# A change to a kernel

A Trainium2 kernel in raw Bass. Each change is traced through the code before it is run; then its result is given, and at the end why.

## The inputs

From the reference program:

~~~python
D_MODEL = 1024
BATCH = 1
SEQ = 256
DEPTH = 2
N_MIXERS = 2
N_LAYERS_A = (DEPTH + 1) // 2
N_LAYERS_B = DEPTH // 2
A_HEADS = 4
A_QK_DIM = D_MODEL // (2 * A_HEADS)
A_V_DIM = D_MODEL // A_HEADS
A_CHUNK = 128
A_HQ = A_HEADS * A_QK_DIM
A_HV = A_HEADS * A_V_DIM
A_IN_COLS = 2 * A_HQ + 2 * A_HV + 2 * A_HEADS
B_HEADS = 8
B_HEAD_DIM = D_MODEL // (2 * B_HEADS)
B_V_DIM = 2 * B_HEAD_DIM
B_ROT_DIM = B_HEAD_DIM // 4
ROPE_THETA = 500000.0
Q_BLOCK = 128
B_IN_COLS = 3 * D_MODEL
N_EXPERTS = 16
N_GROUPS = 4
EXPERTS_PER_GROUP = N_EXPERTS // N_GROUPS
TOP_K = 2
D_EXPERT = 512
MOE_BLOCK = 128
EPS = 1e-6
RW_HEADS = 8
RW_HEAD = 64
RW_DIM = RW_HEADS * RW_HEAD
RW_LORA_W = 64
RW_LORA_A = 64
RW_LORA_G = 128
RW_SPLITS = [RW_DIM, 2 * RW_DIM, 3 * RW_DIM, 3 * RW_DIM + RW_LORA_W,
             3 * RW_DIM + RW_LORA_W + RW_LORA_A]
SG_GROUPS = 4
SG_CHUNK = 128
SG_GROUP_DIM = 128
SG_DIM = SG_GROUPS * SG_GROUP_DIM
AB_IN_DIM = AB_SHIFT_DIM + 2 * SG_DIM
MLA_HEADS = 16
def setup_inputs(seed=0):
    out = dict(first_inputs(seed))
    for name, value in second_inputs(seed + 1).items():
        if name != "x":
            out[name + "_2"] = value
    return out
def setup_inputs(seed=0):
    import zlib
    import numpy as np
    out = dict(_drawn_inputs(seed))
    spreads = {}
    factors = {'a_h_norm': 3.146,
     'b_q_norm': 5.425,
     'b_k_norm': 7.773,
     'b_lam_k1': 2.699,
     'b_lam_k2': 3.351,
     'b_o_norm': 3.678,
     'rw_w2_2': 8.0,
     'rw_a0_2': 2.877,
     'rw_k_k_2': 8.0,
     'rw_k_a_2': 4.887,
     'rw_gn_g_2': 8.0,
     'rw_gn_b_2': 7.707,
     'sg_ln_g_2': 8.0,
     'sg_ln_b_2': 8.0,
     'sg_b_2': 2.749,
     'mla_q_norm_2': 8.0,
     'mla_kv_norm_2': 8.0,
     'moe_b_group_2': 8.0,
     'moe_b_expert_2': 8.0}
    for name, (base, spread) in spreads.items():
        noise = np.random.default_rng([zlib.crc32(name.encode()), seed]).standard_normal(out[name].shape)
        drawn = base * np.exp(spread * noise) if base else spread * noise
        out[name] = jnp.asarray(drawn.astype(out[name].dtype))
    for name, factor in factors.items():
        out[name] = (out[name] * factor).astype(out[name].dtype)
    return out
~~~

## The kernel

This version passes the check below. Parts that the changes do not touch are left out, as marked.

~~~python
from contextlib import ExitStack, contextmanager
import math
import numpy as np
import concourse.bass as bass
from concourse import mybir
F32 = mybir.dt.float32
I32 = mybir.dt.int32
ALU = mybir.AluOpType
ACT = mybir.ActivationFunctionType
AX_X = mybir.AxisListType.X
P = 128
D = 1024
KT = D // P
S = 256
TT = S // P
RING = 6
# ... lines 17 to 31 left out
FIXED = 2
# ... lines 33 to 109 left out
def stage(nc, tag, names):
    names = names.split()
    first = STAGE_SEM0 if STAGE_SEMS[0] != STAGE_SEM0 else STAGE_SEM_END - len(names)
    STAGE_SEMS[0] = first
    with ExitStack() as held:
        sems = [held.enter_context(nc.semaphore(f"{tag}_{n}", num=first + i)) for i, n in enumerate(names)]
        with nc.Block() as block:
            yield (block, *sems)
        nc.gpsimd.sem_clear(range(first, first + len(names)))
# ... lines 119 to 139 left out
class Chip:
    def __init__(self, nc, t, ctx, cnames):
        self.nc, self.t = nc, t
        def sb(name, shape, dt=F32):
            return ctx.enter_context(nc.sbuf_tensor(name, shape, dt))
        self.ring = sb("ring", [P, RING, SLOT])
        self.X = sb("X", [P, KT, S])
        self.H = sb("H", [P, KT, S])
        self.big = sb("scratch", [P, NBUF * BUF])
        self.B = [self.big[:, i * BUF:(i + 1) * BUF] for i in range(NBUF)]
        self.PS = ctx.enter_context(nc.psum_tensor("PS", [P, 8, BANK], F32))
# ... lines 151 to 162 left out
        self.ones = sb("ones", [P, P])
# ... lines 164 to 166 left out
        self.slot_loaded = [ctx.enter_context(nc.semaphore(f"slot_loaded{i}")) for i in range(RING)]
        self.slot_free = [ctx.enter_context(nc.semaphore(f"slot_free{i}")) for i in range(RING)]
# ... lines 169 to 179 left out
        at, _ = VCOL[name]
# ... lines 181 to 188 left out
    def unit(self, u):
        _, a, b = self.plan[u].shape
        return self.ring[:, u % RING, 0:a * b].rearrange("p (a b) -> p a b", b=b)
# ... lines 192 to 203 left out
        _, a, b = x.shape
# ... lines 205 to 209 left out
    def catch_up(self, sp, most=RING):
# ... lines 211 to 226 left out
TOTAL_BANK = 5
class Total:
    def __init__(self, values, acc, squares=None):
        self.values, self.acc, self.squares = values, acc, squares
def project(C, tag, tiles, units, evict, on="act", nb=4, loads=(), late={}, late_evict=None,
            vector=None, vector_end=None, scalar_at={}, tensor_at={}, tensor_end=None, vector_at={}, tensor_step=None, total=None, refills=None):
    nc = C.nc
    u0 = C.used
    last_of = {}
    for i, (u, _, _, _) in enumerate(tiles):
        if u is not None:
            last_of[u] = i
    with stage(nc, tag, "chain summed evicted late_evicted aside reply landed squared added") as (
            block, chain, summed, evicted, late_evicted, aside, reply, landed, squared, added):
        @block.sync
        def _(sp):
            for dst, src in loads:
                sp.dma_start(dst, src).then_inc(landed, 16)
            C.catch_up(sp)
            if refills is None:
                C.refill(sp, u0, units)
            else:
                for v in refills:
                    C.load(sp, v)
            if loads:
                sp.wait_ge(landed, 16 * len(loads))
        def gone(eng, i):
            if i in late:
                eng.wait_ge(late_evicted, sum(j in late for j in range(i + 1)))
            else:
                eng.wait_ge(evicted, sum(j not in late for j in range(i + 1)))
        @block.tensor
        def _(pe):
            seen = -1
            for i, (u, pairs, M, N) in enumerate(tiles):
# ... lines 262 to 266 left out
                if i >= nb:
                    gone(pe, i - nb)
                if late.get(i) is not None:
                    gone(pe, late[i]) if late[i] >= 0 else pe.wait_ge(aside, -late[i])
                for k, (lhsT, rhs) in enumerate(pairs):
# ... lines 272 to 275 left out
                    for x, w in enumerate(sides):
                        last = nc.tensor.matmul(C.PS[m * x:m * x + m, i % nb, 0:N], w, rhs,
                                                start=(k == 0), stop=(k == len(pairs) - 1))
                last.then_inc(summed, 1)
# ... lines 280 to 287 stand in the diff
                if i in vector_at:
                    vector_at[i](eng, link, aside, reply)
                if i in scalar_at:
                    scalar_at[i](eng, aside, evicted)
# ... lines 292 to 294 left out
                if u is not None and last_of[u] == i:
                    eng.sem_inc(C.freed(u0 + u), 1)
# ... lines 297 to 301 left out
            def _(act):
                evictions(act)
        else:
            @block.vector
            def _(dve):
                evictions(dve)
        if total is not None:
            if total.squares is not None:
                @block.scalar
                def _(act):
                    for i in range(len(tiles)):
                        act.wait_ge(evicted, i + 1)
                        nc.scalar.activation(total.squares[:, i, :], total.values[:, i, :], ACT.Square).then_inc(squared, 1)
# ... lines 315 to 321 stand in the diff
                    nc.gpsimd.tensor_tensor(total.acc, v[:, 0, :] if i == 1 else total.acc, v[:, i, :], ALU.add).then_inc(added, 1)
        if late or vector:
            @block.vector
            def _(dve):
                link = linker(dve, chain)
                if vector:
                    vector(dve, link, evicted, aside, reply, landed)
                for i in sorted(late):
                    dve.wait_ge(summed, i + 1)
                    late_evict(link, i, C.PS[0:tiles[i][2], i % nb, 0:tiles[i][3]]).then_inc(late_evicted, 1)
                if vector_end:
                    vector_end(dve, link, evicted)
    C.used += units
def cm_tiles(C, u, x, cols=None, m=P, kt=KT, at=0):
    w = C.unit(C.used + u)
    cols = cols or w.shape[2] - at
    return [(u, [(w[:, k, at + j * m:at + (j + 1) * m], x[:, k, :]) for k in range(kt)], m, S)
            for j in range(cols // m)]
def tm_tiles(C, u, x, kt=KT, cols=slice(None)):
    w = C.unit(C.used + u)
# ... lines 342 to 348 stand in the diff
    x = src if center is None else v(center)
    gb = min(2, groups)
    banks = groups // gb
    by_root = floor is not None
    step = 2
    steps = per * gb // step
    with stage(nc, tag, "chain made mean_sum centered squared square_sum logged root scaled landed normed logits") as (
            block, chain, made, mean_sum, centered, squared, square_sum, logged, root, scaled, landed, normed, logits):
        view = lambda b0: C.PS[:, b0:b0 + banks, :].rearrange("p b (h t) -> p (b h) t", t=S)
        sums, means = view(0), view(4)
# ... lines 359 to 364 stand in the diff
                for dst, s in loads:
                    sp.dma_start(dst, s).then_inc(landed, 16)
                C.catch_up(sp, 2)
                for i in ahead:
                    C.load_spare(sp, i)
                if loads:
                    sp.wait_ge(landed, 16 * len(loads))
        @block.vector
        def _(dve):
            link = linker(dve, chain)
            if before is not None:
                for j in range(groups * per):
                    before(j).then_inc(made, 1)
# ... lines 378 to 405 left out
        def _(act):
# ... lines 407 to 416 left out
            for b in range(banks):
                o, total = out[:, b * gb:b * gb + gb, :], sums[:, b * gb:b * gb + gb, :]
# ... lines 419 to 421 left out
                nc.scalar.activation(o, total, ACT.Sqrt if by_root else ACT.Ln, scale=1.0 / n, **bias).then_inc(
# ... lines 423 to 428 left out
            if affine is not None:
                dst, _, bias = affine
                for k in range(per):
                    act.wait_ge(scaled, k + 1)
                    nc.scalar.activation(dst[:, k, :], dst[:, k, :], ACT.Identity, bias=bias[:, k:k + 1]).then_inc(normed, 1)
# ... lines 434 to 441 left out
        def _(pe):
# ... lines 443 to 451 left out
            if fill_mid is not None:
                fill_mid(pe)
            for b in range(banks if have != "squares" else 0):
                for g in range(b * gb, b * gb + gb):
                    for j in range(per):
                        tile = g * per + j
                        if tile % step == 0:
                            pe.wait_ge(squared, tile // step + 1)
                        last = nc.tensor.matmul(sums[:, g, :], mat, sq[:, tile, :],
                                                start=(j == 0), stop=(j == per - 1))
                last.then_inc(square_sum, 1)
# ... lines 463 to 468 stand in the diff
                for k in range(KT):
                    g = k % router.groups
                    pe.wait_ge(normed, k + 1)
                    last = nc.tensor.matmul(C.PS[w * g:w * g + w, LOGIT_BANK, 0:S], router.weights(C, k, w), affine[0][:, k, :],
                                            start=(k == g), stop=(k + router.groups >= KT))
# ... lines 474 to 486 left out
def modulated_norm(C, tag, gain, shift, scale, loads=(), before=None, ahead=(), router=None, have=None):
    nc = C.nc
    a = C.small[:, 0:KT]
    r = C.B[1][:, 0:S]
    def setup(link):
        link(nc.vector.tensor_scalar(a, scale, 1.0, None, ALU.add))
# ... lines 493 to 501 stand in the diff
    w = C.unit(at)
    for k in range(2):
        for g in range(4):
# ... lines 505 to 507 left out
def ada_fold(C, dve, link, at, acc):
    C.loaded(dve, at)
    w = C.unit(at)
    for k in range(KT):
        c = C.small[:, 8 + k:9 + k]
        last = C.nc.vector.tensor_scalar(acc, w[:, k, :], c, None, ALU.mult) if k == 0 else \
            C.nc.vector.scalar_tensor_tensor(acc, w[:, k, :], c, acc, ALU.mult, ALU.add)
# ... lines 515 to 519 left out
        last = C.nc.tensor.matmul(C.PS[:, bank, at + j:at + j + 1], fold[:, j * P:(j + 1) * P], C.ones[:, 0:1],
                                  start=True, stop=True)
# ... lines 522 to 526 left out
def begin(C):
# ... lines 528 to 534 left out
    with stage(nc, "begin", names) as (block, chain, small_in, x_in, cleared, silu, windowed, squared, square_sum, logged,
                                       root, scaled, summed, taken, turned, modulated):
        @block.sync
        def _(sp):
            for dst, s in first:
                sp.dma_start(dst, s).then_inc(small_in, 16)
            C.load(sp, 0)
            sp.dma_start(C.X[:, :, :], t["x_T"]).then_inc(x_in, 16)
            C.load(sp, 1)
            for u in range(2, RING):
                C.loaded(sp, u - 2)
                C.load(sp, u)
                if u == FIRST:
                    for dst, s in later:
                        sp.dma_start(dst, s).then_inc(C.later_in, 16)
            C.later = 16 * len(later)
            C.pending = list(range(RING, RING + FIRST))
        @block.scalar
        def _(act):
            act.wait_ge(small_in, 16 * len(first))
            nc.scalar.activation(C.small[:, 8:16], C.v("c", 0, 8), ACT.Silu).then_inc(silu, 1)
            table(C, LOG_EXP)
            act.wait_ge(x_in, 16)
            for j in range(0, KT, 2):
                nc.scalar.activation(SQ[:, j:j + 2, :], C.X[:, j:j + 2, :], ACT.Square).then_inc(squared, 1)
            act.wait_ge(square_sum, 1)
            act.wait_ge(cleared, 3)
            nc.scalar.activation(r, C.PS[:, 0, 0:S], ACT.Ln, scale=1.0 / D, bias=C.small[:, EPS_COL:EPS_COL + 1]).then_inc(logged, 1)
            act.wait_ge(logged, 1)
            nc.scalar.activation(r, r, ACT.Exp, scale=-0.5).then_inc(root, 1)
            act.wait_ge(summed, 1)
            nc.scalar.copy(rows, C.PS[:, ADA_BANK, :]).then_inc(taken, 1)
            act.wait_ge(modulated, 1)
            for k in range(0, KT, 2):
                nc.scalar.activation(C.H[:, k, :], C.H[:, k, :], ACT.Identity, scale=a[:, k:k + 1], bias=shift[:, k:k + 1])
        @block.tensor
        def _(pe):
            pe.wait_ge(windowed, 2)
            for u in range(FIRST):
                if u == 2:
                    for j in range(KT):
                        if j % 2 == 0:
                            pe.wait_ge(squared, j // 2 + 1)
                        last = nc.tensor.matmul(C.PS[:, 0, 0:S], C.ones[:, :], SQ[:, j, :], start=(j == 0), stop=(j == KT - 1))
                    last.then_inc(square_sum, 1)
                ada_unit(C, pe, u, u, FIRST - 1)
            nc.tensor.transpose(C.PS[:, 2, 0:P], C.ident[:, :], C.ident[:, :]).then_inc(summed, 1)
            pe.wait_ge(taken, 1)
            for j in range(4):
                last = nc.tensor.transpose(C.PS[:, 1, j * P:(j + 1) * P], rows[:, j * P:(j + 1) * P], C.ident[:, :])
            last.then_inc(turned, 1)
# ... lines 586 to 620 left out
class Filler:
    def __init__(self, C, tiles, slots, kept):
        self.C, self.tiles, self.slots, self.kept = C, tiles, slots, kept
# ... lines 624 to 626 left out
    def fill(self, pe, made, taken):
        self.slot += 1
        upto = KT * len(self.tiles) * self.slot // self.slots
        while self.at < upto:
            t, k = divmod(self.at, KT)
            u, pairs, _ = self.tiles[t]
# ... lines 633 to 652 left out
def attention(C, tag, items, scale, causal, maps, scores, values, combine, buf, mask, fill=(), fill_loads=(), kept=None):
# ... lines 654 to 657 left out
    E = [buf[:, i * W:(i + 1) * W].rearrange("p (m k) -> p m k", m=maps) for i in range(4)]
# ... lines 659 to 665 left out
    ahead = len(first)
    bank = lambda i, w0, w1: C.PS[:, first[i % ahead]:first[i % ahead] + maps, w0:w1]
    filler = Filler(C, fill, 3 * n, kept)
    with stage(nc, tag, "chain scored limit expd probs transposed probs_T pv_done out fill_made fill_taken") as (
# ... lines 670 to 672 left out
            def _(sp):
                for v in fill_loads:
                    C.load(sp, v)
        @block.tensor
        def _(pe):
# ... lines 678 to 680 left out
            for i in range(n + 4):
                if i < n:
# ... lines 683 to 685 left out
                    for m in range(maps):
                        pairs = scores(h, m, qb, nks[i])
# ... lines 688 to 780 left out
class MemoryValues:
    BANKS = (4, 5, 2)
    def __init__(self, C, units, mem):
        self.C, self.units, self.mem = C, units, mem
# ... lines 785 to 787 left out
    def fill(self, pe, n):
        C, M = self.C, self.C.unit(self.mem)
# ... lines 790 to 802 left out
        C = self.C
# ... lines 804 to 819 left out
def mlstm(C):
# ... lines 821 to 833 left out
    tiles = cm_tiles(C, at[0], C.H) + cm_tiles(C, at[1], C.H) + tm_tiles(C, at[2], C.H) + tm_tiles(C, at[3], C.H) \
# ... lines 835 to 906 left out
        def _(act):
            nc.scalar.copy(rows, C.PS[:, ADA_BANK, :]).then_inc(rows_taken, 1)
            table(C, LOG_EXP)
            act.wait_ge(abs_z, 1)
            nc.scalar.activation(tmp, tmp, ACT.Exp, scale=-1.0).then_inc(log1p, 1)
            act.wait_ge(log1p, 1)
            nc.scalar.activation(tmp, tmp, ACT.Ln, bias=1.0).then_inc(log1p, 1)
            act.wait_ge(u_ready, 2)
            nc.scalar.activation(emt, emt, ACT.Exp)
        @block.tensor
        def _(pe):
            pe.wait_ge(rows_taken, 1)
            for j in range(4):
                last = nc.tensor.transpose(C.PS[:, 1, j * P:(j + 1) * P], rows[:, j * P:(j + 1) * P], C.ident[:, :])
            last.then_inc(rows_T, 1)
            keys(pe, 0, 8)
            pe.wait_ge(u_ready, 1)
            for tt in range(TT):
                last = nc.tensor.transpose(C.PS[:, 0, 4 * tt:4 * tt + 4], u[:, tt * P:(tt + 1) * P], C.ident[0:4, 0:4])
            last.then_inc(u_T, 1)
            keys(pe, 8, 6)
# ... lines 928 to 935 left out
    with stage(nc, "ml_mix", names) as (block, chain, bcast, scored, lowered, expd, weighted, summed, abs_den, divided, gated,
                                        squared, square_sum, logged, root, keys_out):
        @block.tensor
        def _(pe):
# ... lines 940 to 955 left out
            def squares(h):
# ... lines 957 to 1010 left out
        def _(pool):
            for h in range(4):
                pool.wait_ge(divided, h + 1)
                w = slice(2 * h, 2 * h + 2)
                nc.gpsimd.tensor_tensor(O[:, w, :], O[:, w, :], NUM[:, w, :], ALU.mult).then_inc(gated, 1)
# ... lines 1016 to 1044 left out
    C.pending = [mem_at + RING, x0 + RING]
# ... lines 1046 to 1071 left out
def diff_attention(C):
# ... lines 1073 to 1083 left out
    tiles = sum([cm_tiles(C, u, C.H) for u in at[0:4]], []) + tm_tiles(C, at[4], C.H) + tm_tiles(C, at[5], C.H)
# ... lines 1085 to 1096 left out
    half = float(np.nextafter(np.float32(math.pi), np.float32(0)))
# ... lines 1098 to 1123 left out
    for n, (X, gain) in enumerate(((Q, C.v("b_q_norm")), (K_, C.v("b_k_norm")))):
# ... lines 1125 to 1128 left out
    with ExitStack() as held:
        squared, square_sum, logged, root, normed, scaled, turned, roped, folded, added_up = (
            held.enter_context(nc.semaphore(f"da_{n}")) for n in (
# ... lines 1132 to 1207 left out
class EarlyKeys:
    BANKS = (5, 6, 5)
    def __init__(self, C):
        self.C, self.unit, self.at = C, C.used, 0
# ... lines 1212 to 1214 left out
    def fill(self, pe, n):
        C = self.C
# ... lines 1217 to 1231 left out
def mla(C, early):
# ... lines 1233 to 1246 left out
    T = C.B[8][:, 1024:2048].rearrange("p (n h t) -> p n h t", n=2, h=2)
    SQ = C.B[4][:, 0:1024]
    C.used += 1
    u0 = C.used
    tiles = cm_tiles(C, 0, C.X) + [(None, [(WK[:, k, :], C.X[:, k, :]) for k in range(KT)], P, S)]
# ... lines 1252 to 1277 left out
    both = tiles3(C.B[5], 0, 4)
    norm(C, "mla_n", both, 2, 2, C.ones[:, :], 256, EPS_COL, SQ, R, post,
         fill=(lambda pe: early.fill(pe, 8), lambda act: early.take(act, nc.scalar.copy, 2)))
    wkv = C.unit(C.used + 1)
    tiles = [(None, [(WQ[:, k, h, :], CQ[:, k, :]) for k in range(2)], P, S) for h in range(16)]
# ... lines 1283 to 1312 left out
    fill = [(k0, [early.product(k, 3) for k in range(KT)], XK[:, 3, :])]
# ... lines 1314 to 1322 left out
    T = tiles3(C.B[0])
    project(C, "mla_out", cm_tiles(C, 0, O) + cm_tiles(C, 1, O), 2, add_alpha(C, T), on="dve")
    return T
def cross_attention(C, tag, src, gain, bias, begun=None):
# ... lines 1327 to 1330 left out
        M, K_, V = tiles3(C.late), [C.H[:, j, :] for j in range(KT)], C.B[5].rearrange("p (t v) -> p t v", t=TT)
        units = 3
        tiles = cm_tiles(C, -4, M)[2:4] + tm_tiles(C, 0, M)
# ... lines 1334 to 1336 left out
        M, V = C.unit(begun.mem), begun.keep()
        K_ = [tiles3(b, 0, 4)[:, j, :] for b in (C.late, C.B[2]) for j in range(4)]
        units = 6
        tiles = tm_tiles(C, 1, M)[1:] + cm_tiles(C, 3, M)
# ... lines 1341 to 1347 left out
    means, squares = C.PS[:, 4, 0:S], C.PS[:, 5, 0:S]
    with ExitStack() as held:
        mean_sum, centered, squared, square_sum, logged, root, scaled, normed = (
            held.enter_context(nc.semaphore(f"{tag}_ln_{n}")) for n in (
# ... lines 1352 to 1396 left out
    T = tiles3(C.B[0])
    at = {}
    if not made:
        C.pending = list(range(begun.mem + RING, C.used + RING))
        at = dict(vector_at={0: lambda dve, link, aside, reply: dve.sem_inc(C.freed(begun.mem), 1)})
    project(C, tag + "out", cm_tiles(C, 0, O) + cm_tiles(C, 1, O), 2, add_alpha(C, T), on="dve",
            total=Total(T, C.B[1][:, 0:S]), **at)
# ... lines 1404 to 1406 left out
        self.E, self.cap = E, CAP
        self.wide = 4 if E == 16 else 3
        self.first_wide = E == 16
        self.htok = C.B[6].rearrange("p (t d) -> p t d", t=TT)
# ... lines 1411 to 1413 left out
        self.yg = b[:, 1024:2048]
# ... lines 1415 to 1436 left out
        self.htok = M.htok
# ... lines 1438 to 1462 left out
def route(C, tag, M, X, hier, ahead, sources):
    nc = C.nc
    E, G = M.E, 4
    per = E // G
    router = ROUTER2 if hier else ROUTER1
# ... lines 1468 to 1478 left out
    pair = take(24)
# ... lines 1480 to 1485 left out
    n, u0 = E - FIXED, C.used
# ... lines 1487 to 1490 left out
    with stage(nc, tag, "chain logits sig chosen ranks ex tokens picked weighed gathered ranked placed ordered") as (
            block, chain, logits, sig, chosen, ranks, ex, tokens, picked, weighed, gathered, ranked, placed, ordered):
        @block.sync
        def _(sp):
            for i in ahead:
                C.load_spare(sp, i)
            sp.wait_ge(ordered, 1)
            es = [sp.value_load(M.order[0:1, x:x + 1], min_val=0, max_val=E - 1) for x in range(2)]
            for j in range(EARLY):
                v = u0 + 3 + j
                sp.wait_ge(C.slot_free[v % RING], v // RING)
                sp.dma_start(C.unit(v), sources[j // 2](es[j % 2])).then_inc(C.slot_loaded[v % RING], 16)
# ... lines 1503 to 1657 left out
def list_left(C, M, link):
    nc, E = C.nc, M.E
    n = 3 * E
    o1 = lambda i: M.list_row[:, i * 96:i * 96 + n]
    live, before, key, one, first = (o1(i) for i in range(5))
# ... lines 1663 to 1682 left out
def build_pick(nc, M, es, wide, done):
# ... lines 1684 to 1696 left out
    last.then_inc(done, 1)
def gather(C, M, w, done, rows=None):
# ... lines 1699 to 1705 left out
        last = nc.tensor.transpose(C.PS[0:rows, 3, tt * P:(tt + 1) * P], M.pick_w[:, tt, 0:rows], C.ident[:, :])
    last.then_inc(done, 1)
def take_gathered(C, M, w, done, rows=None):
# ... lines 1709 to 1712 left out
    nc.scalar.copy(M.gT_next[0:rows, :], C.PS[0:rows, 3, 0:S]).then_inc(done, 1)
def row_product(C, x, ws, bank, col=slice(None), ks=None):
# ... lines 1715 to 1722 left out
def gather_narrow(C, M, done):
# ... lines 1724 to 1729 left out
        last = nc.tensor.transpose(C.PS[:, 1, tt * P:(tt + 1) * P], M.pick_w[:, tt, :], C.ident[:, :])
    last.then_inc(done, 1)
def take_narrow(C, M, done):
    nc = C.nc
    nc.scalar.copy(M.xg[:, :, 0:64], C.PS[:, 0, :].rearrange("p (k c) -> p k c", c=64))
    nc.scalar.copy(M.gT_next, C.PS[:, 1, 0:S]).then_inc(done, 1)
def narrow_hidden(C, M, ws, bank, at, ks):
    nc = C.nc
    for j, k in enumerate(ks):
        for h in range(2):
            for i, w in enumerate(ws):
                g = 2 * h + i
# ... lines 1742 to 1760 stand in the diff
                rows = slice(64 * h, 64 * h + 64)
                last = nc.tensor.matmul(C.PS[:, 4 + 2 * r + h, j * S:(j + 1) * S], M.yg[rows, d * P:(d + 1) * P], M.gT[rows, :],
                                        start=True, stop=True)
                if j == 1:
                    last.then_inc(done, 1)
def accumulate_narrow(C, M, q, done):
# ... lines 1767 to 1769 left out
    nc.vector.tensor_tensor(y, y, C.PS[:, 4 + q, :], ALU.add).then_inc(done, 1)
# ... lines 1771 to 1777 left out
        last = nc.tensor.transpose(C.PS[:, bank, f * P:f * P + w], M.act[0:w, f * P:(f + 1) * P], C.ident[0:w, 0:w])
    return last
def scatter_quarter(C, M, q, w, bank, gT):
    nc = C.nc
    for j in range(2):
        d = 2 * q + j
        last = nc.tensor.matmul(C.PS[:, bank, j * S:(j + 1) * S], M.yg[0:w, d * P:(d + 1) * P], gT[0:w, :],
                                start=True, stop=True)
    return last
def accumulate(C, M, q, bank, done):
    nc = C.nc
    y = M.yacc[:, 2 * q:2 * q + 2, :].rearrange("p j t -> p (j t)")
    nc.vector.tensor_tensor(y, y, C.PS[:, bank, :], ALU.add).then_inc(done, 1)
def experts(C, tag, M, sources, halves, left, left_gate, left_up):
    nc = C.nc
    E, u0, WIDE = M.E, C.used, M.wide
    L = Leftover(C, M)
    pairs = E // 2
    ringed = 6 * pairs - 3
# ... lines 1797 to 1809 stand in the diff
            with eng.If(count > 0):
                with eng.Fori(0, count) as n:
                    body(n)
        def entry(eng, at, n, top):
            return eng.value_load(M.left[0:1, bass.ds(n + at, 1)], min_val=0, max_val=top)
        def pair_experts(eng, at, top):
            return [eng.value_load(M.order[0:1, bass.ds(at + x, 1)], min_val=0, max_val=top) for x in range(2)]
# ... lines 1817 to 1842 left out
        def _(sp):
            def pair(i, first=0):
                es = pair_experts(sp, 2 * i, E - 1)
                for j in range(first, 6):
                    v = u0 + 3 + j
                    src = sources[j // 2](es[j % 2])
                    sp.wait_ge(C.slot_free[v % RING], i + v // RING)
                    sp.dma_start(C.unit(v), src).then_inc(C.slot_loaded[v % RING], 16)
            pair(0, EARLY)
            with sp.Fori(1, pairs - 2) as i:
                pair(i)
            def left_over(n):
                e = entry(sp, 1, n, E - 1)
                parts = [(dst, src(e)) for dst, src in left]
                sp.wait_ge(left_down_done, n + 1)
# ... lines 1858 to 1864 stand in the diff
        def _(pe):
            def scatter(n, base, wide):
                pe.wait_ge(y_taken, times(n, base, 2, 2))
                pe.wait_ge(added, times(n, base, 4, 1))
                if not wide:
                    scatter_narrow(C, M, scattered)
                    return
                for q in range(4):
                    if q == 3:
                        pe.wait_ge(added, times(n, base, 4, 2))
                    scatter_quarter(C, M, q, P, SB[q], M.gT).then_inc(scattered, 1)
            def pair(n, base, wide, wide_before, wide_after):
                def arrived(j):
                    for x in (j, j + 1):
                        if not opening(n, base):
                            u = u0 + x - 3
                            pe.wait_ge(C.slot_loaded[u % RING], times(n, base, 16, 16 * (u // RING + 1)))
                        elif x < 3:
                            C.loaded(pe, u0 + x)
                        else:
                            C.spare_in(pe, x - 3)
                pe.wait_ge(taken, times(n, base, 1, 1))
                arrived(0)
                first, second, down = [[weights(n, base, j + x) for x in range(2)] for j in (0, 2, 4)]
# ... lines 1889 to 1912 left out
                if wide_before is False:
                    pe.wait_ge(added, times(n, base, 4, 2))
# ... lines 1915 to 1920 left out
                if wide_after is not None:
                    pe.wait_ge(picked, times(n, base, 1, 2))
                    if wide_after:
                        gather(C, M, P, gathered)
                    else:
# ... lines 1926 to 1931 stand in the diff
                        row_product(C, M.actT, down, 5 + half, slice(half * 512, (half + 1) * 512)).then_inc(down_done, 1)
                else:
                    narrow_down(C, M, down, 5).then_inc(down_done, 2)
            pe.sem_inc(left_down_done, 1)
            pe.sem_inc(scattered, 4)
            pe.sem_inc(gathered, 1)
            main_pairs(pe, pair)
            scatter(None, pairs - 1, False)
            def left_over(n):
                pe.wait_ge(left_added, n + 1)
                pe.wait_ge(left_picked, n + 1)
                pe.wait_ge(taken, pairs)
# ... lines 1944 to 1956 left out
                last.then_inc(left_act_turned, 1)
                pe.wait_ge(left_actT_ready, n + 1)
# ... lines 1959 to 1963 left out
                last.then_inc(left_down_done, 1)
                pe.wait_ge(left_y_taken, n + 1)
                for d in range(4):
                    for s in range(2):
                        last = nc.tensor.matmul(C.PS[:, 6 * s + d // 2, (d % 2) * S:(d % 2 + 1) * S],
                                                M.yg[sides[s], d * P:(d + 1) * P], L.gT_next[sides[s], :], start=True, stop=True)
# ... lines 1970 to 1976 stand in the diff
                act.wait_ge(first_done if halves else gate_done, times(n, base, 1, 1))
                for j in range(2):
                    free(act, n, base, j)
                if halves:
# ... lines 1981 to 1993 left out
                if wide_after is None:
                    act.wait_ge(scattered, times(n, base, 4, 4))
# ... lines 1996 to 1999 left out
                if wide_after:
                    take_gathered(C, M, P, taken)
                elif wide_after is not None:
                    take_narrow(C, M, taken)
                if wide:
                    for half in range(2):
                        act.wait_ge(down_done, times(n, base, 2, half + 1))
                        if half:
                            for j in range(4, 6):
                                free(act, n, base, j)
                        nc.scalar.copy(M.yg[:, half * 512:(half + 1) * 512], C.PS[:, 5 + half, :]).then_inc(y_taken, 1)
                else:
# ... lines 2012 to 2018 stand in the diff
            main_pairs(act, pair)
            def left_over(n):
                act.wait_ge(left_gathered, n + 1)
                take_gathered(C, L, 64, left_taken, P)
                act.wait_ge(left_gate_done, 2 * n + 1)
                nc.scalar.activation(M.sil[:, 0:S], C.PS[:, 2, 0:S], ACT.Silu).then_inc(left_silu_done, 1)
                act.wait_ge(left_act_turned, n + 1)
                nc.scalar.copy(M.actT.rearrange("p (s t) c -> p s t c", s=2)[:, :, :, 0:64],
                               C.PS[:, 4, 0:S].rearrange("p (t s c) -> p s t c", t=2, s=2)).then_inc(left_actT_ready, 1)
                act.wait_ge(left_down_done, n + 2)
                nc.scalar.copy(M.yg[:, 0:512], C.PS[:, 5, :]).then_inc(left_y_taken, 1)
            act.wait_ge(scattered, 4 * pairs)
# ... lines 2031 to 2034 left out
        def _(dve):
            link = linker(dve, chain)
            def pair(n, base, wide, wide_before, wide_after):
                if wide_after is not None:
                    es = pair_experts(dve, times(n, base, 2, 0), E - 1)
                    dve.wait_ge(gathered, times(n, base, 1, 1))
                    build_pick(nc, M, es, wide_after, picked)
                dve.wait_ge(silu_done, times(n, base, 1, 1))
                dve.wait_ge(up_done, times(n, base, 1, 1))
                for j in range(2, 4):
                    free(dve, n, base, j)
                if wide:
                    nc.vector.tensor_tensor(act_columns(M, slice(0, P)), hidden(M.sil), hidden(C.PS[:, 3, :]),
                                            ALU.mult).then_inc(act_ready, 1)
                else:
                    nc.vector.tensor_tensor(M.act[:, 0:S].rearrange("s (f p) -> s p f", f=4), hidden(M.sil[:, 0:S]),
                                            hidden(C.PS[:, 3, 0:S]), ALU.mult).then_inc(act_ready, 1)
                if wide_before is not None:
                    add(n, base, wide_before)
            def add(n, base, wide):
                for q in range(4):
                    dve.wait_ge(scattered, times(n, base, 4, q + 1))
# ... lines 2057 to 2061 left out
            dve.sem_inc(added, 4)
            nc.vector.memset(M.yacc, 0.0).then_inc(added, 1)
# ... lines 2064 to 2102 left out
def moe1(C, tag, l):
    t = C.t
    M = Moe(C, 16)
    gu, dn = moe1_rows(t, l)
    src = (lambda e: gu[e, :, 0:4, :], lambda e: gu[e, :, 4:8, :], lambda e: dn[e])
    route(C, tag + "r", M, C.H, False, (2,), src)
    both = M.ow_gu.rearrange("p (k n) -> p k n", k=KT)
    down = by_blocks(t["moe_w_down"][l])
# ... lines 2111 to 2116 left out
def moe2(C, tag, l):
    t = C.t
    M = Moe(C, 32)
    g, u, d = moe2_rows(t, l)
    src = (lambda e: g[e], lambda e: u[e], lambda e: d[e])
    route(C, tag + "r", M, C.X, True, (1, 2), src)
    gate, up = (M.ow_gu[:, i * 4096:(i + 1) * 4096].rearrange("p (k n) -> p k n", k=KT) for i in range(2))
    down = by_blocks(t["moe_w_down_2"][l])
    experts(C, tag + "e", M, src, False, [(gate, src[0]), (up, src[1]), (M.ow_down, lambda e: down[e])], gate, up)
    T = M.yacc
# ... lines 2127 to 2139 left out
def mixer_ab(C, close):
    nc = C.nc
    B = C.B
    half = lambda b, i: tiles3(b, 4 * i, 4)
# ... lines 2144 to 2148 left out
    ws = B[3][:, 0:512].rearrange("p (g t) -> p g t", g=4)
# ... lines 2150 to 2156 left out
    tiles = cm_tiles(C, 0, C.X) + tm_tiles(C, 1, C.X) + cm_tiles(C, 2, C.X)
# ... lines 2158 to 2193 left out
        both = lambda x: x.unsqueeze(1).to_broadcast([P, TT, 512])
# ... lines 2195 to 2219 left out
    values = MemoryValues(C, (C.used + 8, C.used + 9), C.used + 10)
# ... lines 2221 to 2227 left out
    K2, E = half(B[6], 0), half(B[6], 1)
# ... lines 2229 to 2365 left out
    def bank(b):
        return C.PS[:, b, :].rearrange("p (h c) -> p h c", c=P)
    names = ("chain product ut um ot w_begun nt mb mk squared taken applied grown turned x0_ready solved_a solved_d finished")
    with stage(nc, "rw_tri", names) as (block, chain, product, ut, um, ot, w_begun, nt, mb, mk, squared, taken, applied, grown,
# ... lines 2370 to 2372 left out
        def _(pe):
            def products(tb, b, lhs, rhs):
                tc = slice(tb * P, (tb + 1) * P)
                for j in range(4):
                    for g in range(2):
                        rw, pair = rows[4 * g + j]
# ... lines 2379 to 2387 left out
            def squares(tb, n):
# ... lines 2389 to 2491 left out
        def _(pool):
            for tb in range(TT):
                for g in range(2):
                    pool.wait_ge(ut, 2 * tb + g + 1)
                    nc.gpsimd.tensor_tensor(WT[:, hs[g], :], UT[:, hs[g], :], ident4, ALU.add).then_inc(w_begun, 1)
        @block.scalar
        def _(act):
            for tb in range(TT):
                for n in range(3):
                    for g in range(2):
                        act.wait_ge(squared, 6 * tb + 2 * n + g + 1)
                        nc.scalar.copy(UM[:, hs[g], :], bank(bk(tb, 0) + g)).then_inc(taken, 1)
                        if n == 0:
                            act.wait_ge(w_begun, 2 * tb + g + 1)
                        if n < 2:
                            nc.scalar.copy(UT[:, hs[g], :], bank(bk(tb, 2) + g)).then_inc(taken, 1)
                act.wait_ge(turned, 2 * tb + 1)
                for g in range(2):
                    nc.scalar.copy(X0[:, hs[g], 0:64], bank(bk(tb, 6))[:, :, 64 * g:64 * g + 64]).then_inc(x0_ready, 1)
                act.wait_ge(turned, 2 * tb + 2)
                nc.scalar.copy(X0[:, :, 64:128], C.PS[:, bk(tb, 6) + 1, :].rearrange("p (i c) -> p i c", c=64)).then_inc(x0_ready, 1)
                for n, (dst, b) in enumerate(((Y, 0), (Zs, 2))):
                    act.wait_ge(applied, 12 * tb + 7 + 2 * n)
                    nc.scalar.copy(dst[:, hs[0], :], bank(bk(tb, b))).then_inc(solved_a, 1)
# ... lines 2516 to 2519 left out
    unit = Hf[:, 0:64]
# ... lines 2521 to 2593 left out
        def _(act):
            act.wait_ge(added_u, 1)
            for q in range(4):
                nc.scalar.copy(US[:, :, q, :, :], C.PS[:, 4 + q, :].rearrange("p (t j v) -> p t j v", t=TT, j=4)).then_inc(u_taken, 1)
            act.wait_ge(shown, 1)
            nc.scalar.copy(YT[64:128, :, :], C.PS[64:128, 2:4, :].rearrange("p b (j t) -> p (b j) t", t=S))
        @block.gpsimd
        def _(pool):
            nc.gpsimd.tensor_tensor(unit, C.ident[:, 0:64], C.ident[:, 64:128], ALU.add).then_inc(united, 1)
            pool.wait_ge(united, 1)
            nc.gpsimd.tensor_tensor(DG, unit.unsqueeze(1).unsqueeze(1).to_broadcast([P, NC, 4, 64]),
                                    PCc.unsqueeze(3).to_broadcast([P, NC, 4, 64]), ALU.mult).then_inc(diagonal, 1)
# ... lines 2606 to 2628 left out
    def setup(link):
# ... lines 2630 to 2639 left out
    norm(C, "rw_gn", YT, 4, 1, C.ones64[:, :], 64, GN_EPS_COL, B[7][:, 0:1024], RN, post, center=YI, setup=setup,
         fill=(lambda pe: values.fill(pe, 8), lambda act: values.take(act, 2)))
    T = tiles3(B[0])
# ... lines 2643 to 2678 left out
def two_blocks(nc, t, cnames, out):
    with ExitStack() as ctx:
        C = Chip(nc, t, ctx, cnames)
        C.plan, C.spare_plan, C.dynamic = weight_plan(t)
        begin(C)
        close = None
        for l in range(2):
# ... lines 2686 to 2689 left out
            modulated_norm(C, f"n2_{l}", C.v("norm2", 8 * l, 8), mod[:, 24:32], mod[:, 32:40], ahead=(0, 1), router=ROUTER1, have="squares")
            close = moe1(C, f"moe1_{l}", l)
        for l in range(2):
            gb = lambda n: (C.v(f"ln{n}_g_2", 8 * l, 8), C.v(f"ln{n}_b_2", 8 * l, 8))
            T, begun = (mla(C, early), None) if l else mixer_ab(C, close)
            T = cross_attention(C, f"xa{l}", T, *gb(1), begun)
            memory = [] if l else [(tiles3(C.late), t["mem_T"])]
# ... lines 2697 to 2713 stand in the diff
    parts = []
    for n, w in VECTORS:
        if n == "b_if":
            a = np.zeros((P, 2), np.float32)
            a[0:4] = np.asarray(x["a_b_if"]).reshape(2, 4).T
# ... lines 2719 to 2762 left out
~~~

## The check

Each version is built for the chip and then run in the instruction-level simulator with its race detector on. The run must end, and the outputs must be finite and agree with the reference within bounds. A version can fail by a data race, a semaphore race, a deadlock, NaN or inf, wrong values, a read of memory that it has not written, or a refusal by the build. The simulator fills memory that was never written with NaN and refuses most reads of bytes that still belong to an earlier tile.

## Change 1, to the kernel above

~~~diff
--- before.py
+++ after.py
@@ -280,8 +280,15 @@
             if tensor_end:
                 tensor_end(pe, aside, reply)
             if total is not None:
-                pe.wait_ge(added, len(tiles) - 1)
-                nc.tensor.matmul(C.PS[:, TOTAL_BANK, 0:S], C.ones[:, :], total.acc, start=True, stop=True)
+                pe.wait_ge(added, len(tiles) - 2)
+                nc.tensor.matmul(C.PS[:, TOTAL_BANK, 0:S], C.ones[:, :], total.acc, start=True, stop=False)
+                if total.squares is None:
+                    gone(pe, len(tiles) - 1)
+                    last = total.values[:, len(tiles) - 1, :]
+                else:
+                    pe.wait_ge(squared, len(tiles))
+                    last = total.squares[:, len(tiles) - 1, :]
+                nc.tensor.matmul(C.PS[:, TOTAL_BANK, 0:S], C.ones[:, :], last, start=False, stop=True)
         def evictions(eng):
             link = linker(eng, chain)
             for i, (u, _, M, N) in enumerate(tiles):
@@ -315,7 +322,7 @@
             @block.gpsimd
             def _(pool):
                 v, done = (total.values, evicted) if total.squares is None else (total.squares, squared)
-                for i in range(1, len(tiles)):
+                for i in range(1, len(tiles) - 1):
                     pool.wait_ge(done, i + 1)
                     if i > 1:
                         pool.wait_ge(added, i - 1)
@@ -342,7 +349,7 @@
     return [(u, [(x[:, k, tt * P:(tt + 1) * P], w[:, k, cols]) for k in range(kt)], P, w[:, 0, cols].free_size())
             for tt in range(TT)]
 def norm(C, tag, src, groups, per, mat, n, eps, sq, out, post=None, affine=None, center=None, floor=None,
-         setup=None, loads=(), before=None, ahead=(), router=None, fill=None, fill_mid=None, have=None):
+         setup=None, loads=(), before=None, ahead=(), router=None, fill=None, fill_mid=None, have=None, store=None):
     nc = C.nc
     v = lambda x: x if len(x.shape) == 3 else x.rearrange("p (j t) -> p j t", t=S)
     src, sq = v(src), v(sq)
@@ -359,6 +366,13 @@
         total = C.PS[:, TOTAL_BANK, 0:S].unsqueeze(1)
         sums = total if have == "squares" else sums
         means = total if have == "means" else means
+        if store is not None:
+            @block.sync
+            def _(sp):
+                for j in range(0, KT, 2):
+                    sp.wait_ge(normed, j + 2)
+                    sp.dma_start(store[:, j:j + 2, :], affine[0][:, j:j + 2, :]).then_inc(landed, 16)
+                sp.wait_ge(landed, 16 * (KT // 2))
         if loads or ahead or C.pending:
             @block.sync
             def _(sp):
@@ -463,6 +477,8 @@
             if fill is not None:
                 fill[0](pe)
             if router is not None:
+                for k in range(6 if have == "squares" else 4):
+                    nc.tensor.matmul(C.PS[:, 3, 0:S], C.ones[:, :], src[:, k, :], start=True, stop=True)
                 if loads:
                     pe.wait_ge(landed, 16 * len(loads))
                 w = P // router.groups
@@ -493,9 +509,10 @@
         link(nc.vector.tensor_tensor(a, a, gain, ALU.mult))
     norm(C, tag, C.X[:, :, :], 1, KT, C.ones[:, :], D, EPS_COL, C.B[0], r.unsqueeze(1),
          affine=(C.H[:, :, :], a, shift), setup=setup, loads=loads, before=before, ahead=ahead, router=router, have=have)
-def layer_norm(C, tag, src, g, b, loads=(), before=None, ahead=(), router=None, fill=None, fill_mid=None, have=None):
+def layer_norm(C, tag, src, g, b, loads=(), before=None, ahead=(), router=None, fill=None, fill_mid=None, have=None,
+               store=None):
     norm(C, tag, src, 1, KT, C.ones[:, :], D, LN_EPS_COL, C.B[1], C.B[3][:, 0:S].unsqueeze(1),
-         affine=(C.X[:, :, :], g, b), center=C.B[2], loads=loads, before=before, ahead=ahead, router=router, fill=fill, fill_mid=fill_mid, have=have)
+         affine=(C.X[:, :, :], g, b), center=C.B[2], loads=loads, before=before, ahead=ahead, router=router, fill=fill, fill_mid=fill_mid, have=have, store=store)
 ADA_BANK = 7
 def ada_unit(C, pe, at, u, last_u=23):
     C.loaded(pe, at)
@@ -1742,19 +1759,21 @@
                 last = nc.tensor.matmul(C.PS[32 * g:32 * g + 32, bank, 0:S], M.xg[:, k, 32 * i:32 * i + 32],
                                         w[:, j, at + S * h:at + S * h + S], start=(k == 0), stop=(k == KT - 1))
     return last
-def narrow_down(C, M, ws, bank):
+def narrow_down(C, M, ws, bank, fs=range(4)):
     nc = C.nc
     aT = M.actT_narrow
-    for f in range(4):
+    for f in fs:
         for h in range(2):
             for i, w in enumerate(ws):
                 g = 2 * h + i
                 last = nc.tensor.matmul(C.PS[32 * g:32 * g + 32, bank, :], aT[:, f, 32 * i:32 * i + 32],
                                         w[:, f, 512 * h:512 * h + 512], start=(f == 0), stop=(f == 3))
     return last
-def scatter_narrow(C, M, done):
+def scatter_narrow(C, M, done, before=None):
     nc = C.nc
     for r in range(2):
+        if before is not None:
+            before(r)
         for j in range(2):
             for h in range(2):
                 d = 2 * r + j
@@ -1797,13 +1816,13 @@
     SB = (7, 5, 6, 7)
     names = "picked gathered taken first_done gate_done up_done silu_done act_ready act_turned actT_ready down_done y_taken scattered added gT_moved chain listed"
     names += " left_gate_in left_up_in left_down_in left_picked left_gathered left_taken left_gate_done left_silu_done left_act_ready"
-    names += " left_act_turned left_actT_ready left_down_done left_y_taken left_scattered left_added"
+    names += " left_act_turned left_actT_ready left_down_done left_y_taken left_scattered left_added down_begun"
     sides = [slice(0, 64), slice(64, 128)]
     with stage(nc, tag, names) as (block, picked, gathered, taken, first_done, gate_done, up_done, silu_done, act_ready, act_turned,
                                    actT_ready, down_done, y_taken, scattered, added, gT_moved, chain, listed,
                                    left_gate_in, left_up_in, left_down_in, left_picked, left_gathered, left_taken, left_gate_done,
                                    left_silu_done, left_act_ready, left_act_turned, left_actT_ready, left_down_done, left_y_taken,
-                                   left_scattered, left_added):
+                                   left_scattered, left_added, down_begun):
         def blocks(eng, body):
             eng.wait_ge(listed, 1)
             count = eng.value_load(M.left[0:1, 0:1], min_val=0, max_val=MAXLEFT)
@@ -1858,7 +1877,17 @@
                 for (dst, src), landed in zip(parts, (left_gate_in, left_up_in, left_down_in)):
                     sp.dma_start(dst, src).then_inc(landed, 16)
             blocks(sp, left_over)
-            pair(pairs - 2)
+            es = pair_experts(sp, 2 * (pairs - 2), E - 1)
+            places = [u0 + 3 + j for j in range(6)]
+            for j in range(4):
+                v = places[j]
+                sp.wait_ge(C.slot_free[v % RING], pairs - 2 + v // RING)
+                sp.dma_start(C.unit(v), sources[j // 2](es[j % 2])).then_inc(C.slot_loaded[v % RING], 16)
+            for x, v in enumerate(places[4:]):
+                sp.wait_ge(C.slot_free[v % RING], pairs - 2 + v // RING)
+                sp.dma_start(C.unit(v)[:, 0:3, :], sources[2](es[x])[:, 0:3, :]).then_inc(down_begun, 16)
+            for x, v in enumerate(places[4:]):
+                sp.dma_start(C.unit(v)[:, 3:4, :], sources[2](es[x])[:, 3:4, :]).then_inc(C.slot_loaded[v % RING], 16)
             C.pending = list(range(u0 + ringed, u0 + ringed + RING))
             C.catch_up(sp, 2)
         @block.tensor
@@ -1926,6 +1955,12 @@
                         gather_narrow(C, M, gathered)
                 pe.wait_ge(actT_ready, times(n, base, 1, 1))
                 pe.wait_ge(added, times(n, base, 4, 4 if wide else 3))
+                if wide_after is None:
+                    pe.wait_ge(down_begun, 32)
+                    narrow_down(C, M, down, 5, range(0, 3))
+                    arrived(4)
+                    narrow_down(C, M, down, 5, range(3, 4)).then_inc(down_done, 2)
+                    return
                 arrived(4)
                 if wide:
                     for half in range(2):
@@ -1970,7 +2005,10 @@
                 last.then_inc(left_scattered, 1)
             blocks(pe, left_over)
             pair(None, pairs - 1, False, None, None)
-            scatter(None, pairs, False)
+            pe.wait_ge(added, 4 * pairs + 1)
+            scatter_narrow(C, M, scattered, lambda r: pe.wait_ge(y_taken, 2 * pairs + 1 + r))
+            for k in range(4):
+                nc.tensor.matmul(C.PS[:, 2, 0:S], C.ones[:, :], M.htok[:, 0, 0:S], start=True, stop=True)
         @block.scalar
         def _(act):
             def pair(n, base, wide, wide_before, wide_after):
@@ -2012,7 +2050,11 @@
                     act.wait_ge(down_done, times(n, base, 2, 2))
                     for j in range(4, 6):
                         free(act, n, base, j)
-                    nc.scalar.copy(M.yg[:, 0:512], C.PS[:, 5, :]).then_inc(y_taken, 2)
+                    if wide_after is None:
+                        for half in (slice(0, S), slice(S, 2 * S)):
+                            nc.scalar.copy(M.yg[:, half], C.PS[:, 5, half]).then_inc(y_taken, 1)
+                    else:
+                        nc.scalar.copy(M.yg[:, 0:512], C.PS[:, 5, :]).then_inc(y_taken, 2)
             act.sem_inc(y_taken, 2)
             act.sem_inc(taken, 1)
             warm(C, ACT.Silu)
@@ -2697,17 +2739,12 @@
             layer_norm(C, f"ln2_{l}", T, *gb(2), moe2_loads(C, l) + memory, ahead=(0,), router=ROUTER2, have="means")
             T, last = moe2(C, f"moe2_{l}", l)
             if l:
-                layer_norm(C, "ln3_1", T, *gb(3), (), last)
+                layer_norm(C, "ln3_1", T, *gb(3), (), last, store=out)
             else:
                 early = EarlyKeys(C)
                 layer_norm(C, "ln3_0", T, *gb(3), (), last, fill=(lambda pe: early.fill(pe, 12), None),
                            fill_mid=lambda pe: early.fill(pe, 4))
         assert C.used == len(C.plan)
-        with stage(nc, "end", "stored") as (block, stored):
-            @block.sync
-            def _(sp):
-                sp.dma_start(out, C.X[:, :, :]).then_inc(stored, 16)
-                sp.wait_ge(stored, 16)
 def column(a):
     return np.ascontiguousarray(np.asarray(a, np.float32).reshape(-1, P).T)
 def lay_out(x):
~~~

### Trace

1. The hunks in order.
 - `project`: the PE total in `TOTAL_BANK` 5 becomes two matmuls, with waits on `added`, `evicted` or `squared`; Pool adds one tile fewer.
 - `norm`/`layer_norm`: a `store` argument adds a sync block (`normed`, `landed`, reads X, writes `out`).
 - `norm` router part: 6 or 4 spare matmuls into bank 3 from `src`.
 - `narrow_down` takes `fs`; `scatter_narrow` takes `before`.
 - `experts`: new semaphore `down_begun`; SP splits the last pair's down loads in two; PE's last pair splits its down product; the last scatter gets per-`r` waits on `y_taken`; four spare matmuls go to bank 2; ACT copies bank 5 to `M.yg` in two halves.
 - `two_blocks`: the "end" stage goes, and `ln3_1` gets `store=out`.

2. `project`, with 8 tiles. Pool now runs i = 1..6, giving 6 increments of `added`, and PE waits for `len(tiles) - 2` = 6. `acc` then holds tiles 0..6. The second matmul adds tile 7 with `start=False, stop=True` in the same bank and columns. Is tile 7 written? Without squares, `gone(pe, 7)` waits `evicted` 8; with squares, PE waits `squared` 8, raised in order by ACT. The sum covers tiles 0..7 once. Work banks are `i % nb`, 0..3, so bank 5 is apart. This closes.

3. `store`. ACT raises `normed` once per k, in order. SP waits j+2 = 2, 4, 6, 8 and sends X columns j and j+1, which nothing printed writes afterwards. `landed` rises by 16 four times and is waited once at 64, the full total; with `loads=()` nobody else uses it. The removed end stage had only its own DMA and wait. If `C.pending` is not empty, a second sync block is added in the same Block; the body of `catch_up` is left out, but it would follow the first on the same queue. No fault shows.

4. Spare router matmuls: they read `src[:, k, :]` for k < 6 (X in `modulated_norm`) or k < 4 (T in `ln2`). Is `src` being changed in the stage? The affine destination is H for X and X for T, while the squares, the centre and the root go to B[0], or to B[1], B[2] and B[3]. The ones operand and `src` are fp32 SBUF. Bank 3 is not a sums bank (0), a means bank (4) or the total (5). The value of `LOGIT_BANK` is left out; if it were 3, the writes come from the same engine and the first logit matmul of each group has `start` set. This closes.

5. Semaphore count: the names go from 32 to 33, unpacked in the same order, `down_begun` last in both. The numeric bounds of the pool are left out, so nothing can be concluded.

6. SP last pair: `places` = u0+3 .. u0+8, the same waits `pairs - 2 + v // RING` as `pair(pairs - 2)`. Places 4 and 5 get rows 0:3 with `down_begun` (16 each, total 32), then row 3 with `slot_loaded` 16. PE waits `down_begun` 32 before f = 0..2, and 32 means both DMAs are complete. Then `arrived(4)` waits both `slot_loaded` counts before f = 3. `start=(f == 0)` and `stop=(f == 3)` still hold once each, and nothing else writes bank 5 between. ACT frees the slots only after `down_done`, so later loads cannot overtake either part. This closes.

7. `y_taken` counts. The initial value is 2, and each pair adds 2. Before the last pair's copies the value is 2 + 2(pairs-1) = 2·pairs. The first half brings 2·pairs+1, the second 2·pairs+2. PE waits `2 * pairs + 1 + r`: r=0 needs the first half, r=1 both. `added` 4·pairs+1 equals the old `times(None, pairs, 4, 1)`: 5 at the start plus 4(pairs-1). Counts agree.

8. Does r=0 read only the first half of `yg`? d = 2r + j = 0, 1, so columns 0:256, and the first copy is `slice(0, S)` = 0:256. Source bytes are covered. r=1 uses d = 2, 3, columns 256:512, after both copies.

9. Where does r=0 write? `C.PS[:, 4 + 2 * r + h, j * S:(j + 1) * S]` gives banks 4 and 5 for h = 0, 1, and banks 6 and 7 for r=1. The down product was put in bank 5 by `narrow_down(C, M, down, 5, ...)`, and ACT reads it by `nc.scalar.copy(M.yg[:, half], C.PS[:, 5, half])`. After the first copy, ACT reads bank 5 columns 256:512. At that moment PE has been released by `y_taken` = 2·pairs+1. It issues j=0,h=0 (bank 4), j=0,h=1 (bank 5, columns 0:256), j=1,h=0 (bank 4), j=1,h=1 (bank 5, columns 256:512).

10. Does anything else order the second copy before those writes? The old code waited `y_taken` 2·pairs+2 before any scatter. The `added` wait precedes and concerns earlier accumulations only. The wait for 2·pairs+2 stands at r=1, after both bank 5 writes. PE's queue order says nothing about ACT. So the last write covers exactly the cells that ACT reads in its second copy, with no semaphore between. Both touch all 128 partitions. The Trainium skill's PSUM page also says a TensorE write and a ScalarE read of one bank and quadrant at the same time raise a collision, even at disjoint columns; the j=0,h=1 write meets that too. The fault is on the straight path of every `experts` call.

11. The rest: the bank 2 spare matmuls come after the last scatter; ACT's Silu read of bank 2 for this pair precedes `act_ready` and `actT_ready`, which PE waited for. `M.htok` is an input of the gather and is already written. This closes.

12. Weighing: the sums, the store and the split load hold on the printed lines. The split scatter lets PE write bank 5 while ACT still reads its second half, and no wait covers it. The forecast is that the race detector reports PE against ACT on PSUM bank 5 in the first `experts` stage.

Verdict before the run: it fails with a data race (chance of passing: 4 in 100).

### Result

The version failed with a data race.

~~~text
PsumBankConflict: PSUM bank conflict (core 0): PE WRITE(PS) and the earlier Activation READ(PS) both use PSUM bank 5, partitions 0-31, and nothing orders them: the earlier instruction is Activation instruction #157 and engine PE is only synchronized with Activation instructions through #156.
Prior Instruction I-2947 : ACT TensorCopy out=[dt.float32@scratch_set+17664:[[20480, 128], [1, 256]]] in=[dt.float32@PS_set+2816:[[4096, 128], [1, 256]]]  update:S[moe1_0e_y_taken]++1
Current Instruction I-2743 :  PE Matmult out=[dt.float32@PS_set+2560:[[4096, 128], [1, 256]]] in=[dt.float32@scratch_set+1329152:[[20480, 64], [1, 256]], dt.float32@scratch_set+1328128:[[20480, 64], [1, 128]]] start_tensor_calc=True stop_tensor_calc=True tile_size=(64, 128) tile_position=(64, 0) 
  Fi
~~~

## Trying a fix

Steps 9 and 10 found this fault. `PS_set+2560` is the PE write of bank 5, columns 0:256 (`j=0, h=1`); `PS_set+2816` is ACT instruction #157, the second half-copy, columns 256:512. PE is synchronized only through #156. The message is cut after `Fi`.

~~~diff
--- before.py
+++ after.py
@@ -1958,7 +1958,7 @@
                 if wide_after is None:
                     pe.wait_ge(down_begun, 32)
-                    narrow_down(C, M, down, 5, range(0, 3))
+                    narrow_down(C, M, down, 3, range(0, 3))
                     arrived(4)
-                    narrow_down(C, M, down, 5, range(3, 4)).then_inc(down_done, 2)
+                    narrow_down(C, M, down, 3, range(3, 4)).then_inc(down_done, 2)
                     return
                 arrived(4)
@@ -2053,5 +2053,5 @@
                     if wide_after is None:
                         for half in (slice(0, S), slice(S, 2 * S)):
-                            nc.scalar.copy(M.yg[:, half], C.PS[:, 5, half]).then_inc(y_taken, 1)
+                            nc.scalar.copy(M.yg[:, half], C.PS[:, 3, half]).then_inc(y_taken, 1)
                     else:
                         nc.scalar.copy(M.yg[:, 0:512], C.PS[:, 5, :]).then_inc(y_taken, 2)
~~~

The last down product moves to bank 3, outside the scatter's banks 4 to 7, so both half-copies can overlap the first scatter. DVE's read of bank 3 raises `act_ready`; `actT_ready` likely follows it through the left-out transpose, and PE waits for that. With `wide_after` None no gather uses bank 3. All counts stay. The risks are a left-out use of bank 3 and a later fault in `store` or the spare matmuls. Chance of passing: 87 in 100.

The patched version passed the check.

The run confirms that with the product in bank 3 the reported conflict is gone; the patched version was not run on a chip. It cures the fault and gives up no part of the change. The forecast's "both half-copies can overlap the first scatter" is false: `2 * pairs + 1 + r` at r=0 still waits for the first, so only the second can. That `actT_ready` follows `act_ready` was a guess at left-out lines; no run tested `store` or the spare matmuls alone.

## Why change 1 failed

PSUM is guarded by bank and quadrant, so the waits that release a writer have to cover the other engines' accesses to that bank in the quadrants to be written, whatever their columns. The PSUM page of the Trainium skill gives that rule. Before the change, the wait for 2·pairs+2 in `scatter` let no write begin until the whole bank had been copied.

The hazard is also one on a chip. By the same page, such an overlap raises `PSUM_COLLISION` and can corrupt the read.

The trace in hindsight. The forecast was right. Steps 9 and 10 decided it: they set the r=0 banks against the second half-copy, and showed that the only wait for 2·pairs+2 stands at r=1. Step 10 also named the reported pair of accesses. The counts in step 7 recompute: 2+2(pairs-1) = 2·pairs, then +1 and +2 from the halves, and 5+4(pairs-1) = 4·pairs+1 for `added`.

Step 4 is inexact for `modulated_norm`: there the root goes to `C.B[1]`, not `C.B[0]`, which leaves `src` untouched all the same. Step 11 rested partly on left-out lines: for the last pair, the matmuls that fill bank 2, ACT's Silu read of it and PE's wait for `act_ready` are not printed, and neither is the writer of `M.htok`. The patched version keeps the spare matmuls, the `store` block and the split down load, so the doubts in steps 3, 4, 5 and 11 are settled for this check only. No second fault showed.

To carry over. When a wait for a whole PSUM copy is split into waits for its halves, list the banks that another engine writes after the first half's wait. If one is the bank the second half still reads, in the same quadrants, that write needs a wait that covers the second half too, even at other columns.
